# A change to a kernel

A Trainium2 kernel in raw Bass. Each change is traced through the code before it is run; then its result is given, and at the end why.

## The inputs

From the reference program:

~~~python
D_MODEL = 2048
BATCH = 1
SEQ = 128
DEPTH = 1
DEC_BATCH = 1
DEC_SEQ = 256
PAST_LEN = 128
GRID_W = 64
EPS = 1e-6
F32 = jnp.float32
SSD_HEADS = 16
SSD_HEADDIM = 64
SSD_INNER = SSD_HEADS * SSD_HEADDIM
SSD_GROUPS = 4
D_STATE = 64
CONV_W = 5
CHUNK = 128
XBC_DIM = SSD_INNER + 2 * SSD_GROUPS * D_STATE
N_HEADS = 16
KV_HEADS = 4
HEAD_DIM = 64
ATTN_INNER = N_HEADS * HEAD_DIM
KV_INNER = KV_HEADS * HEAD_DIM
Q_BLOCK = 128
ROPE_THETA = 10000.0
POOL_GROUPS = 4
POOL_INNER = 1024
POOL_GROUP_DIM = POOL_INNER // POOL_GROUPS
POOL_WINDOWS = (2, 4, 8, 16)
N_BRANCHES = 3
N_EXPERTS = 16
N_EXPERT_GROUPS = 4
EXPERTS_PER_GROUP = N_EXPERTS // N_EXPERT_GROUPS
TOP_K = 2
D_FF = 512
IN_SPLITS = (SSD_INNER, XBC_DIM, SSD_HEADS, SSD_HEADS, ATTN_INNER, KV_INNER, KV_INNER, POOL_INNER)
D_IN = SSD_INNER + XBC_DIM + 2 * SSD_HEADS + ATTN_INNER + 2 * KV_INNER + POOL_INNER + N_BRANCHES * D_MODEL
kernel_name = 'hybrid_dit_prefix_step'
~~~

The reference program's inputs, by name, type and shape:

~~~text
x_prompt: float32 [1, 128, 2048]
x_sample: float32 [1, 256, 2048]
cache_k: float32 [1, 1, 128, 4, 64]
cache_v: float32 [1, 1, 128, 4, 64]
state_ssd_fwd: float32 [1, 1, 16, 64, 64]
state_ssd_bwd: float32 [1, 1, 16, 64, 64]
c: float32 [1, 2048]
c_ctx: float32 [2048]
w_ada: float32 [1, 2048, 12288]
b_ada: float32 [1, 12288]
norm_mix: float32 [1, 2048]
norm_ffn: float32 [1, 2048]
w_in: float32 [1, 2048, 11296]
conv_w: float32 [1, 5, 1536]
conv_b: float32 [1, 1536]
a_log: float32 [1, 2, 16]
dt_bias: float32 [1, 2, 16]
d_skip: float32 [1, 16]
ssd_norm: float32 [1, 1024]
q_norm: float32 [1, 64]
k_norm: float32 [1, 64]
pool_w: float32 [1, 4, 256, 256]
pool_scale: float32 [1, 1024]
w_ssd_out: float32 [1, 1024, 2048]
w_attn_out: float32 [1, 1024, 2048]
w_pool_out: float32 [1, 1024, 2048]
w_out: float32 [1, 2048, 2048]
w_router: float32 [2048, 16]
b_router: float32 [16]
w_gate_ff: float32 [1, 16, 2048, 512]
w_up_ff: float32 [1, 16, 2048, 512]
w_down_ff: float32 [1, 16, 512, 2048]
norm_final: float32 [2048]
~~~

## The kernel

This version passes the check below. Parts that the changes do not touch are left out, as marked.

~~~python
import contextlib
import concourse.bass as bass
from concourse import mybir
from concourse.bass import ds
import numpy as np
F32 = mybir.dt.float32
F32R = mybir.dt.float32r
I32 = mybir.dt.int32
ACT = mybir.ActivationFunctionType
ALU = mybir.AluOpType
AX = mybir.AxisListType.X
P = 128
# ... lines 13 to 15 left out
T = T_CTX + T_LAT
# ... lines 17 to 21 left out
NCH = T // P
POOL_WINDOWS = (2, 4, 8, 16)
NE, NG = 16, 4
# ... lines 25 to 31 left out
ADA_START = [0, 4, 1, 5, 2, 6, 3, 7]
# ... lines 33 to 55 left out
class Net:
    def __init__(self, nc, io):
# ... lines 58 to 61 left out
        self.ident = sb("ident", [P, P], F32)
# ... lines 63 to 78 left out
        self.bank = [nc.alloc_psum_tensor(f"bank{i}", [P, 512], F32) for i in range(8)]
# ... lines 80 to 93 left out
        self.order += [pool + 4 * g + t for g in POOL_ORDER for t in range(4)] + list(range(pool + 2 * POOL_BLOCKS, out)) \
            + [out + 16 * (j // 8) + OUT_ORDER.index((kind, j % 8)) for kind, j in OUT_SLOTS]
# ... lines 96 to 121 left out
    def place(self, k):
# ... lines 123 to 135 left out
    def split_high(self, act, k):
        n = self.place(k)
# ... lines 138 to 140 left out
        self.nc.scalar.activation(self.whi[:, k % W, :], self.raw[:, n % R, :], ACT.Copy).then_inc(self.hi_done, 1)
    def split_low(self, dve, k):
        n = self.place(k)
# ... lines 144 to 176 left out
MERGE_ORDER = among(12, "ooaao" * 4)
OUT_ORDER = among(8, "aaoo" * 4)
OUT_OWN = 2 * KB
OUT_BETWEEN = (2, 5, 8, 11, 14, 17, 20, 23)
# ... lines 181 to 188 stand in the diff
MERGE_ADA_END = MERGE_ORDER.index(("ada", ADA_BODY - 1))
def cond_blocks(N, n, a, bank):
    for kk in range(2):
        k, c = 2 * a + kk, slice(kk * 512, kk * 512 + 512)
        j = slice(32 * (k % 4), 32 * (k % 4) + 32)
        last = N.nc.tensor.matmul(bank[j, :], N.cst[:, k, :], N.raw[:, n % R, c], start=(k < 4), stop=(k >= KB - 4))
    last.then_inc(N.ada_used, 1)
def part_add(N, eng, ops, i, body, n):
    a, kk, g = n // 4, n // 2 % 2, n % 2
    p, k = i + N.ada0, 2 * a + kk
    done = 32 * (p - PART_CHUNKS[0]) + n
    tile = N.tile(i, body, MERGE_ORDER.index(("ada", a)))
# ... lines 201 to 208 left out
def part_fold(N, pe, p):
    _s_row, s_fold, s_add = N.ada_sems
    pe.wait_ge(N.s_part, 32 * (p - PART_CHUNKS[0] + 1))
    pe.wait_ge(s_add, p)
    for q in range(4):
        for g in range(2):
            last = N.nc.tensor.matmul(N.bank[6][:, 2 * q + g:2 * q + g + 1], N.parts[:, p % N.parts.shape[1], g, q * P:q * P + P],
                                      N.ones[:, 0:1], start=True, stop=True)
    last.then_inc(s_fold, 1)
    N.folded = p + 1
def cond_fold(N, pe, p):
    s_row, s_fold, s_add = N.ada_sems
# ... lines 221 to 223 left out
    for q in range(4):
        last = N.nc.tensor.matmul(N.bank[6][:, 2 * q:2 * q + 2], N.ada_rows[:, q * P:q * P + P], N.cond_sum[:, :], start=True,
                                  stop=True)
    last.then_inc(s_fold, 1)
    N.folded = p + 1
def gap_fold(N, pe, i, rows):
# ... lines 230 to 236 stand in the diff
    _s_row, s_fold, s_add = N.ada_sems
    dve.wait_ge(s_fold, p + 1)
    N.nc.vector.tensor_tensor(N.mods[:, 4 * ch:4 * ch + 4, :], N.bank[bank][:, at:at + 8].rearrange("p (q g) -> p q g", g=2),
                              N.b_ada[:, 4 * ch:4 * ch + 4].unsqueeze(2).to_broadcast([P, 4, 2]), ALU.add).then_inc(s_add, 1)
def ada_product(N, pe, i, n, a):
    N.wait_landed(pe, n)
    if a == 0:
        pe.wait_ge(N.ada_sems[0], i + N.ada0 - N.by_dve)
    cond_blocks(N, n, a, N.bank[7])
def ada_row(N, act, i):
    act.wait_ge(N.ada_used, (i + N.ada0 + 1 - N.by_dve) * ADA_BODY)
    N.nc.scalar.activation(N.ada_rows[:, :], N.bank[7][:, :], ACT.Copy).then_inc(N.ada_sems[0], 1)
def ada_fold(N, pe, i):
    cond_fold(N, pe, i + N.ada0)
def ada_add(N, dve, i):
    cond_bias(N, dve, i + N.ada0, i + N.ada0)
# ... lines 253 to 270 left out
class Scan(Side):
    STEPS = 30
    def __init__(self, N):
        self.N = N
        S, keep, sem = N.S, N.keep, N.sem
# ... lines 276 to 279 left out
        after, N.at = N.at, S["xs_at"]
        S["hi"] = self.ohi = keep("ssd_out_hi", [P, 8, T], F32R)
        S["lo"] = self.olo = keep("ssd_out_lo", [P, 8, T], F32R)
        N.at = max(N.at, after)
# ... lines 284 to 295 left out
        N.at = csb_at
        self.dv, self.du, self.ds, self.dq, self.dp, self.dr, self.dsp = [
            keep("dt_" + n, [32, T], F32) for n in ("v", "u", "s", "q", "p", "r", "sp")]
        N.at = S["ptl_at"] = csb_at
        S["v"] = keep("v_heads", [P, 2, T], F32)
        N.at = N.merged_at
# ... lines 302 to 309 left out
        (self.s_ld, self.s_v, self.s_abs, self.s_exp, self.s_dtr, self.s_tp, self.s_dttok, self.s_aexp, self.s_atok, self.s_cs,
         self.s_cstok, self.s_rows, self.s_rowst, self.s_x2t, self.s_btok) = [
            sem("sc_" + n) for n in ("loads", "v", "abs", "exp", "dtr", "dtT", "dttok", "aexp", "atok", "cs", "cstok",
                                     "rows", "rows_stored", "xT", "btok")]
# ... lines 314 to 323 left out
    def rows(self, g):
# ... lines 325 to 354 left out
    def pe(self, pe):
        N, B, nc = self.N, self.N.bank, self.N.nc
# ... lines 357 to 359 left out
        for c in range(NCH):
            last = nc.tensor.transpose(B[7][:, c * 32:c * 32 + 32], self.dsp[:, c * P:(c + 1) * P], N.ident[0:32, 0:32])
# ... lines 362 to 377 left out
        for f in range(2):
            for i in range((4, 2)[f]):
                c, b = (2 * f + i // 2), 8 + i % 2
                last = nc.tensor.transpose(B[5 + f][:, i * P:i * P + P], xs[:, b, c * P:(c + 1) * P], N.ident[:, :])
            last.then_inc(self.s_x2t, 1)
        def turn(n):
# ... lines 384 to 387 left out
            for c in range(NCH):
                for i in range(2):
                    out = B[7][:, c * 256 + i * P:c * 256 + i * P + P] if c < 2 else B[4][:, 256 + i * P:256 + i * P + P]
                    last = nc.tensor.transpose(out, xs[:, 2 * g + i, c * P:(c + 1) * P], N.ident[:, :])
            last.then_inc(self.s_x2t, 1)
            if d == 0:
                rows, gg = self.rows(g), g // 2
# ... lines 395 to 401 left out
        for n, (g, d) in enumerate(self.steps):
            ec, xd, xdd, s1 = self.parts(n)
            rows, gg = self.rows(g), g // 2
# ... lines 405 to 438 left out
    def act(self, act):
        N, B, A = self.N, self.N.bank, self.N.nc.scalar.activation
# ... lines 441 to 450 left out
        A(self.dttok[:, :, :], B[7][:, 0:96], ACT.Copy).then_inc(self.s_dttok, 1)
        yield from hold(3)
        act.wait_ge(self.s_cs, 3)
        A(cstok[:, :, :], B[7][:, 128:224], ACT.Copy).then_inc(self.s_cstok, 1)
        A(N.rs_t[0:32, :], B[5][0:32, 0:T], ACT.Copy).then_inc(self.s_rows, 1)
        A(N.rs_v[0:32, :], B[6][0:32, 0:T], ACT.Copy).then_inc(self.s_rows, 1)
        yield from hold(self.STEPS - 15)
        act.wait_ge(self.s_x2t, 2)
        A(self.btok[:, 0:2, :], B[5][:, :], ACT.Copy).then_inc(self.s_btok, 1)
        A(self.btok[:, 2, :], B[6][:, 0:256], ACT.Copy).then_inc(self.s_btok, 1)
        act.wait_ge(self.s_cstok, 1)
        def states(n):
            g, d = self.steps[n]
            rows = self.rows(g)
            act.wait_ge(self.s_st, n + 1)
            A(self.stout[rows, g // 2, d, :], B[3][rows, 0:256], ACT.Copy).then_inc(self.s_stout, 1)
        for n, (g, d) in enumerate(self.steps):
            ec = self.ecs[n % 2]
            rows, row = self.rows(g), csb[:, n % 2]
# ... lines 470 to 472 left out
            A(ec[rows, :, :], csb[rows, n % 2, :, T_CTX:T], ACT.Exp).then_inc(self.s_ec, 1)
# ... lines 474 to 494 left out
        for b in range(8):
            act.wait_ge(self.s_norm, b + 1)
            A(self.ohi[:, b, :], z[:, b, :], ACT.Copy, scale=0.5).then_inc(self.s_ohi, 1)
            if b == 3:
                yield
    def dve(self, dve, st):
        N, B, V = self.N, self.N.bank, self.N.nc.vector
# ... lines 502 to 520 left out
        st.chain(V.scalar_tensor_tensor(out=dp[:, :], in0=dp[:, :], scalar=1.0, in1=ds_[:, :], op0=ALU.add, op1=ALU.mult))
        dve.wait_ge(self.s_v, 1)
        st.chain(V.tensor_scalar(dv[:, :], dv[:, :], 0.0, None, ALU.max))
        V.scalar_tensor_tensor(out=dsp[:, :], in0=dp[:, :], scalar=2.0, in1=dv[:, :], op0=ALU.mult, op1=ALU.add)\
# ... lines 525 to 528 left out
        V.scalar_tensor_tensor(out=cstok[:, :, :], in0=dttok[:, :, :], scalar=-1.0,
                               in1=self.aexp[:, :].unsqueeze(1).to_broadcast([P, NCH, 32]), op0=ALU.mult, op1=ALU.mult)\
# ... lines 531 to 541 left out
        for n, (g, d) in enumerate(self.steps):
            ec, xd, xdd, s1 = self.parts(n)
            rows, gg = self.rows(g), g // 2
# ... lines 545 to 547 left out
            pick = slice(0, 2) if d == 0 else slice(0, 3, 2)
# ... lines 549 to 583 left out
            V.tensor_tensor(s1[rows, :], s1[rows, :], B[4][rows, 0:256], ALU.add).then_inc(self.s_s1, 1)
            dve.wait_ge(self.s_s1, n + 1)
            V.tensor_tensor(ec[rows, :, :], ec[rows, :, :],
                            xs[rows, 10 + gg, T_CTX:T].unsqueeze(1).to_broadcast([64, 4, T_LAT]), ALU.mult).then_inc(self.s_cd, 1)
# ... lines 588 to 611 left out
def mix_phase(N):
# ... lines 613 to 616 left out
    rows = N.ada_rows = N.keep_top("ada_rows", [P, 512], F32)
    N.cond_sum = N.keep_top("cond_sum", [P, 2], F32)
    xt = N.xt = N.merged
    N.at = N.arena
    S = N.S = {}
# ... lines 622 to 629 left out
    N.at = S["xs_at"] - 4 * (PADW - 4) * 4
    acc = N.keep("conv_sums", [P, 2, PADW - 4], F32)
    th = N.keep("conv_tanh", [P, 2, PADW - 4], F32)
    N.at = S["q_at"]
    wdh = N.keep("w_dt_hi", [P, KB, P], F32R)
    wdl = N.keep("w_dt_lo", [P, KB, P], F32R)
    N.at = S["btok_at"]
# ... lines 637 to 653 left out
    N.ada_sems, N.ada0 = (s_row, s_fold, s_add), chunks
    scan.s_fin = s_fin
    N.evac, N.blk0 = sem("block_evacuated"), blocks
    N.gate_read, N.out_read, N.m0 = sem("gate_bank_read"), sem("out_bank_read"), 0
    B = N.bank
    with nc.Block() as block:
        @block.sync
        def _(sp):
# ... lines 662 to 664 left out
            sp.dma_start(N.ident[:, :], io.ident).then_inc(consts_in, 16)
# ... lines 666 to 692 left out
        def _(act):
# ... lines 694 to 698 left out
            def row_copy(p):
                act.wait_ge(N.ada_used, body * (p + 1))
                A(rows[:, :], B[p % 2][:, :], ACT.Copy).then_inc(s_row, 1)
# ... lines 702 to 727 left out
            def evacuate(b):
                act.wait_ge(N.used, 2 * b + 2)
                out = B[b % 2][:, 0:T]
                if b < zb:
                    act.wait_ge(s_conv, b + 1)
                    A(pad[:, b % 2, 2:2 + T_CTX], out[:, 0:T_CTX], ACT.Copy)
                    A(pad[:, b % 2, 6 + T_CTX:6 + T], out[:, T_CTX:T], ACT.Copy).then_inc(N.evac, 1)
                elif b < zb + 8:
# ... lines 736 to 739 left out
                    A(z[:, j, :], out, ACT.Copy).then_inc(N.evac, 1)
                else:
# ... lines 742 to 746 left out
                    A(q[:, j, :] if j < 8 else kf[:, j - 8, 0:T] if j < 10 else v[:, j - 10, :], out, ACT.Copy).then_inc(N.evac, 1)
            for s in range(2 * blocks):
                N.act_hi(act, 0, 0, tiles + s)
                if s == 0:
                    A(wdh[:, :, 0:32], wdt[:, :, :], ACT.Copy).then_inc(s_dhi, 1)
# ... lines 752 to 762 left out
        def _(dve):
# ... lines 764 to 774 left out
            V.reduce_sum(N.cond_sum[:, :], N.ident[:, :].rearrange("p (j c) -> p c j", j=4)[:, 0:2, :], AX).then_inc(s_sumsel, 1)
            def add(p):
                ch = ADA_START[p]
# ... lines 778 to 897 left out
def merge_phase(N, ohi, olo, first, name, side=None, lead=0, parts=None):
# ... lines 899 to 906 left out
    with nc.Block() as block:
# ... lines 908 to 916 left out
        def _(pool):
            side.pool(pool)
            if parts == "pool":
                for i in range(iters):
                    if i:
                        pool.wait_ge(N.ada_sems[1], N.ada0 + i)
# ... lines 923 to 1035 left out
class Attention(Side):
    def __init__(self, N):
        self.N = N
        S, keep, sem = N.S, N.keep, N.sem
        self.q, self.kf, self.v = S["q"], S["kf"], S["v"]
        N.at = S["ptl_at"]
        self.ptl = keep("probs_t_lat", [P, 2, 3, T_LAT], F32)
        end, N.at = N.at, S["ptl_at"] + 2 * T * 4
        self.sq = keep("head_squares", [P, 2, T], F32)
        N.at = max(N.at, end)
        self.vt = keep("v_tok", [P, 4, 256], F32)
        N.at = N.arena
# ... lines 1048 to 1050 left out
        end, N.at = N.at, at
        self.pr = keep("probs", [P, 4, T], F32)
        N.at = max(N.at, end)
# ... lines 1054 to 1086 left out
    def pe(self, pe):
        N, B, mm, units = self.N, self.N.bank, self.N.nc.tensor.matmul, self.units
# ... lines 1089 to 1119 left out
        for u in range(U + 3):
            w = u - 2
            if 0 <= w < U:
                pe.wait_ge(N.ada_sems[2], N.folded)
# ... lines 1124 to 1158 left out
    def act(self, act):
        N, B, A, units = self.N, self.N.bank, self.N.nc.scalar.activation, self.units
        U = len(units)
        for b in range(10):
# ... lines 1163 to 1165 left out
            if b == 2:
                act.wait_ge(self.s_vT, 2)
                A(self.vt[:, 0:2, :], B[2][:, :], ACT.Copy).then_inc(self.s_v, 1)
                A(self.vt[:, 2, :], B[3][:, 0:256], ACT.Copy).then_inc(self.s_v, 1)
# ... lines 1170 to 1172 left out
        for u in range(U + 4):
            w = u - 4
            if 0 <= w < U and units[w][1] == 2:
                act.wait_ge(self.s_pv, 2 * units[w][0] + 2)
                A(self.q[:, units[w][0], :], B[5][:, 0:T], ACT.Copy).then_inc(self.s_o, 1)
            w = u - 2
            if 0 <= w < U:
                j, t = units[w]
                for a in range(2):
# ... lines 1182 to 1184 left out
                    if t == 0:
                        A(self.ptc[:, a, :], B[(4, 6)[a]][:, 0:P], ACT.Copy).then_inc(self.s_pte, 1)
                    else:
                        A(self.ptl[:, a, :, (t - 1) * P:t * P], B[(4, 6)[a]][:, 0:T], ACT.Copy).then_inc(self.s_pte, 1)
# ... lines 1189 to 1199 left out
        N, B, V, units = self.N, self.N.bank, self.N.nc.vector, self.units
# ... lines 1201 to 1251 left out
class HeadsSplit(Side):
    def __init__(self, N):
        self.N = N
        N.at = N.arena
        self.s_hi, self.s_lo = N.sem("heads_hi"), N.sem("heads_lo")
    def act(self, act):
        S = self.N.S
        for j in range(8):
            self.N.nc.scalar.activation(S["hi"][:, j, :], S["q"][:, j, :], ACT.Copy).then_inc(self.s_hi, 1)
        yield
    def dve(self, dve, st):
        S = self.N.S
# ... lines 1264 to 1271 left out
class Pooling(Side):
# ... lines 1273 to 1275 left out
        self.N = N
        N.at = N.arena
        S = N.S = {}
# ... lines 1279 to 1291 left out
    def bank(self, i, e):
        return self.N.bank[2 + 2 * (i % 2) + e][:, 0:T]
# ... lines 1294 to 1301 left out
    def evacuate(self, act, b, done):
        N, (i, j) = self.N, divmod(b, 2)
# ... lines 1304 to 1308 left out
        for (lo, hi), o in zip(SEG, self.at):
            last = N.nc.scalar.activation(self.pad[:, i % 2, j, o:o + hi - lo], N.bank[b % 2][:, lo:hi], ACT.Copy)
        last.then_inc(N.evac, 1)
    def act(self, act):
        for u in range(self.STEPS):
            if u in self.HIGH:
                i = self.HIGH.index(u)
# ... lines 1316 to 1318 left out
                for e in range(2):
                    act.wait_ge(self.s_mm, 2 * i + e + 1)
                    self.N.nc.scalar.activation(self.ohi[:, 2 * g + e, :], self.bank(i, e), ACT.Copy,
                                                scale=self.psc[:, 2 * g + e:2 * g + e + 1]).then_inc(self.s_hi, 1)
            yield
    def dve(self, dve, st):
        V, N = self.N.nc.vector, self.N
# ... lines 1326 to 1344 left out
        def low(i):
            for e in range(2):
                b = 2 * POOL_ORDER[i] + e
                dve.wait_ge(self.s_hi, 2 * i + e + 1)
                V.scalar_tensor_tensor(out=self.olo[:, b, :], in0=self.bank(i, e), scalar=self.psc[:, b:b + 1],
                                       in1=self.ohi[:, b, :].bitcast(F32), op0=ALU.mult, op1=ALU.subtract).then_inc(self.s_lo, 1)
        dve.wait_ge(self.s_ld, 48)
        for u in range(self.STEPS):
            if u in self.SUMS:
                pooled(self.SUMS.index(u))
            if u in self.LOW:
                low(self.LOW.index(u))
            yield
    def pe(self, pe):
        for u in range(self.STEPS):
            if u in self.PRODUCTS:
                i = self.PRODUCTS.index(u)
# ... lines 1362 to 1367 left out
                for e in range(2):
                    for k in range(2):
                        last = self.N.nc.tensor.matmul(self.bank(i, e), self.pw[:, 2 * g + k, e * P:(e + 1) * P],
                                                       self.dif[:, i % 2, k, :], start=(k == 0), stop=(k == 1))
                    last.then_inc(self.s_mm, 1)
            if u == self.STEPS - 1:
                pe.wait_ge(self.s_lo, 2 * NG)
            yield
def split_merged_phase(N):
    nc = N.nc
    s_hi, s_lo, x_in = N.sem("merged_hi"), N.sem("merged_lo"), N.sem("x_again")
    with nc.Block() as block:
        @block.scalar
        def _(act):
            for b in range(4):
                nc.scalar.activation(N.hhi[:, 4 * b:4 * b + 4, :], N.merged[:, 4 * b:4 * b + 4, :], ACT.Copy, scale=0.5)\
# ... lines 1384 to 1408 left out
FF_ORDER = [(kind, j, u) for kind, j in (
    ("gate", 0), ("up", 0), ("gate", 1), ("down", 0), ("up", 1), ("gate", 2), ("down", 1), ("up", 2), ("gate", 3),
    ("up", 3), ("down", 2), ("down", 3)) for u in range(8)]
GATE_END = [FF_ORDER.index(("gate", j, 7)) for j in range(4)]
UP_END = [FF_ORDER.index(("up", j, 7)) for j in range(4)]
ACT_TR = [min(UP_END[j] + 5, FF_ORDER.index(("down", j, 0))) for j in range(4)]
OUT_SPLIT = [FF_ORDER.index(("down", 3, 2 * c + 1)) + 2 for c in range(3)]
LAST_SCATTER = {OUT_SPLIT[1]: (0, 1), OUT_SPLIT[2]: (2, 3)}
# ... lines 1417 to 1422 stand in the diff
    def __init__(self, N):
        sb, sem = N.keep, N.sem
        N.at, kept_top, N.top = N.arena, N.top, N.nc.sbuf_usable_end // 32 * 32
        N.gate_w = sb("half_gate_weights", [P, NCH, NE], F32)
        N.slot = sb("slot_in_group", [P, NCH, NG], F32)
        N.most = sb("most_in_group", [P, 1], I32)
        N.iota = sb("slot_numbers", [P, P], F32)
        self.sr = sb("slot_this_round", [P, NCH, NG], F32)
        self.gws = sb("slot_weights", [P, NG, 4], F32)
        self.gcur = sb("slot_weights_now", [P, 4], F32)
        pick_at = N.at
        self.pick = sb("pick", [P, NCH, NG, P], F32R)
        place_at = N.at = pick_at + KB * (P + NE) * 4
        self.place = sb("place", [P, NG + 1, T], F32R)
        after, N.at = N.at, pick_at
        self.turn = sb("ident_and_w_router", [P, KB, P + NE], F32)
        assert N.at <= place_at
        N.at = place_at
        self.lgp = sb("logit_parts", [P, NCH * NE, KB], F32)
# ... lines 1442 to 1444 left out
        N.at = place_at
        self.row3 = sb("cond_row_last", [P, 512], F32)
        N.at = place_at + NCH * NE * KB * 4
        self.row2 = sb("cond_row_before", [P, 512], F32)
# ... lines 1449 to 1456 left out
        after, N.at = N.at, at
# ... lines 1458 to 1462 left out
        N.at = at
        self.shift = sb("shift_rows", [P, 2, KB, P + NE], F32)
        self.u = sb("x_scaled", [P, KB, T], F32)
        assert N.at <= kept_top
        self.h = sb("h_by_token", [P, 4, 2, P + NE], F32)
        self.rows = sb("shift_turned", [32, P], F32)
        self.br = sb("b_router_sb", [P, NE], F32)
        self.before = sb("index_before", [P, 4, 4], F32)
        self.tri = sb("tri_upto", [P, P], F32)
        self.const = sb("logit_const_parts", [P, 2 * NE], F32)
        self.rv, self.ry, self.rt = [sb("root_" + n, [P, NCH], F32) for n in ("v", "y", "t")]
        self.lt, self.ex, self.sc, self.bi, self.wt = [
            sb("router_" + n, [P, NCH * NE], F32) for n in ("logits", "exp", "scores", "biased", "weights")]
        self.ah, self.af = sb("rank_ahead", [P, 12, 4, 4], F32), sb("rank_equal", [P, 12, 4, 4], F32)
        self.rk, self.sel = sb("rank_in_group", [P, 12, 4], F32), sb("selected", [P, 12, 4], F32)
        self.gs, self.gr, self.gb = [sb("group_" + n, [P, NCH, NG], F32) for n in ("score", "rank", "best")]
# ... lines 1479 to 1481 left out
        N.at, N.top = after, kept_top
        names = ("picked", "place_tr", "place", "weights", "weights_sb", "steps", "gathered", "pair", "gated", "tanh",
                 "silu", "act", "act_tr", "act_hi", "act_lo", "y_hi", "y_lo", "scattered", "x_added", "gate_now",
                 "squares", "sums", "y", "y_stored", "diagonal", "root")
        (self.s_pick, self.s_ptr, self.s_pl, self.s_w, self.s_ws, self.st_sem, self.s_ga, self.s_pr, self.s_gt, self.s_th,
         self.s_si, self.s_act, self.s_at, self.s_ah, self.s_al, self.s_yh, self.s_yl, self.s_sc, self.s_x,
         self.s_gc, self.s_sq, self.s_sum, self.s_y, self.s_out, self.s_diag, self.s_root) = [sem("ff_" + n) for n in names]
def out_phase(N, E):
    nc, io, xt, B, sem = N.nc, N.io, N.merged, N.bank, N.sem
    iters = KB // 4
    own = {s: N.tile0 + OUT_SLOTS.index(("own", s)) for s in range(OUT_OWN)}
    cond = {a: N.tile0 + OUT_SLOTS.index(("ada", a)) for a in range(iters * ADA_BODY)}
    ada0, rows0 = N.ada0, N.ada0 - N.by_dve
# ... lines 1495 to 1508 left out
    with nc.Block() as block:
        @block.sync
        def _(sp):
            for s in range(len(OUT_SLOTS) - GAP_PICK):
                N.load(sp, N.tile0 + s + R)
                if s == 1:
                    sp.dma_start(E.turn[:, :, P:P + NE], io.w_router[:, :, 0:NE]).then_inc(s_ld, 16)
# ... lines 1516 to 1518 left out
                if s == 4:
                    sp.wait_ge(s_rows, 1)
                    sp.dma_start(flat.rearrange("(q f) -> q f", f=P), E.rows[:, :]).then_inc(s_st, 16)
# ... lines 1522 to 1529 left out
        def _(pool):
            nc.gpsimd.memset(E.shift[:, :, :, P:P + NE], 0.0).then_inc(s_zero, 1)
        @block.scalar
        def _(act):
            A = nc.scalar.activation
            def of_block(m):
# ... lines 1536 to 1539 left out
                for g, (lo, hi) in enumerate(SEG):
                    A(E.u[:, m, lo:hi], xt[:, m, lo:hi], ACT.Copy, scale=N.mod_a[:, m, g:g + 1]).then_inc(s_u, 1)
            for s in range(OUT_OWN):
                if s + LEAD < OUT_OWN:
                    N.split_high(act, N.own(own[s]) + LEAD)
                if s == 1:
                    act.wait_ge(s_bt, 1)
                    A(E.rows[:, :], B[5][0:32, 0:P], ACT.Copy).then_inc(s_rows, 1)
# ... lines 1548 to 1550 left out
                if s == 3:
                    A(E.turn[:, :, 0:P], N.ident[:, :].unsqueeze(1).to_broadcast([P, KB, P]), ACT.Copy).then_inc(s_turn, 1)
                if s == 17:
                    act.wait_ge(s_cs, 1)
                    act.wait_ge(s_zero, 1)
                    A(E.shift[:, :, 0, P:P + NE], two(B[5][:, 0:2 * NE]), ACT.Copy).then_inc(s_cl, 1)
                if s == OUT_BETWEEN[-1] + 2:
                    act.wait_ge(N.ada_used, (rows0 + 1) * ADA_BODY)
                    A(N.ada_rows[:, :], B[7][:, :], ACT.Copy).then_inc(N.ada_sems[0], 1)
            of_block(KB - 1)
            act.wait_ge(N.used, N.own(own[OUT_OWN - 1]) + 1)
            for n, (q, c) in enumerate(units):
                if n == GAP_UNITS[ADA_BODY - 1] + 2:
                    act.wait_ge(N.ada_used, (rows0 + 2) * ADA_BODY)
                    act.wait_ge(N.ada_sems[1], ada0 + 1)
                    A(N.ada_rows[:, :], B[7][:, :], ACT.Copy).then_inc(N.ada_sems[0], 1)
                act.wait_ge(s_h, n + 1)
                A(N.hhi[:, 2 * q:2 * q + 2, c * P:(c + 1) * P], E.h[:, n % 4, :, 0:P], ACT.Copy).then_inc(s_hh, 1)
                A(E.lgp[:, c * NE:(c + 1) * NE, 2 * q:2 * q + 2].rearrange("p e a -> p a e"), E.h[:, n % 4, :, P:P + NE], ACT.Copy)\
# ... lines 1570 to 1573 left out
            A(E.row2[:, :], B[7][:, :], ACT.Copy).then_inc(N.ada_sems[0], 1)
        @block.vector
        def _(dve):
# ... lines 1577 to 1589 left out
            for s in range(OUT_OWN):
# ... lines 1591 to 1600 left out
                if s == 10:
                    dve.wait_ge(s_ld, 80)
                    for g in range(2):
                        V.tensor_tensor(E.lgp[:, g * NE:(g + 1) * NE, :].rearrange("p e k -> p k e"), E.turn[:, :, P:P + NE],
                                        shift[:, :, g:g + 1].to_broadcast([P, KB, NE]), ALU.mult).then_inc(s_cp, 1)
                    dve.wait_ge(s_cp, 2)
                    V.reduce_sum(E.const[:, :], E.lgp[:, 0:2 * NE, :], AX).then_inc(s_cp, 1)
# ... lines 1608 to 1620 left out
            for n, (q, c) in enumerate(units):
# ... lines 1622 to 1625 left out
                V.scalar_tensor_tensor(out=E.h[:, n % 4, :, :], in0=two(B[ring[q % 2][c]][:, 0:2 * (P + NE)]), scalar=E.ry[:, c:c + 1],
# ... lines 1627 to 1637 left out
            st.chain(V.tensor_tensor(bi[:, :].rearrange("p (c e) -> p c e", c=NCH), sc[:, :].rearrange("p (c e) -> p c e", c=NCH),
                                     E.br[:, :].unsqueeze(1).to_broadcast([P, NCH, NE]), ALU.add))
# ... lines 1640 to 1654 left out
            st.chain(V.tensor_tensor(N.gate_w[:, :, :], w3, E.den[:, :].unsqueeze(2).to_broadcast([P, NCH, NE]), ALU.mult))
# ... lines 1656 to 1659 left out
            st.chain(V.reduce_max(E.cm[:, :], B[0][:, 16:16 + NG], AX))
            st.chain(V.tensor_copy(N.most[:, :], E.cm[:, :]))
        @block.tensor
        def _(pe):
            mm = nc.tensor.matmul
            for s in range(OUT_OWN):
                if s % 2 == 0:
                    pe.wait_ge(s_x, s + 2)
                if s == OUT_BETWEEN[-1] + 4:
                    cond_fold(N, pe, ada0)
                N.pe_tile(pe, 0, 0, own[s] - N.tile0, B[s // 2 % 2][:, 0:T], N.hhi, N.hlo, 8 * (s % 2), KB)
                if s in OUT_BETWEEN:
                    ada_product(N, pe, 0, cond[OUT_BETWEEN.index(s)], OUT_BETWEEN.index(s))
                if s == 0:
                    nc.tensor.transpose(B[5][0:32, 0:P], shift.rearrange("p k g -> p (k g)"), N.ident[:, :]).then_inc(s_bt, 1)
                if s == 14:
                    pe.wait_ge(s_cp, 3)
                    pe.wait_ge(s_rows, 1)
                    mm(B[5][:, 0:2 * NE], N.ones[:, :], E.const[:, :], start=True, stop=True).then_inc(s_cs, 1)
            gap = iter([(a // ADA_BODY, a) for a in range(ADA_BODY, iters * ADA_BODY - GAP_PICK)])
# ... lines 1680 to 1683 left out
            for n, (q, c) in enumerate(units):
                bank = B[ring[q % 2][c]]
# ... lines 1686 to 1688 left out
                elif q == 1:
                    pe.wait_ge(s_cl, 1)
                    pe.wait_ge(N.ada_sems[2], ada0 + 1)
                    pe.wait_ge(s_x, 2 * KB + 4)
                for b in range(2):
                    last = mm(bank[:, b * (P + NE):(b + 1) * (P + NE)], E.u[:, 2 * q + b, c * P:(c + 1) * P], E.turn[:, 2 * q + b, :],
                              start=True, stop=True)
                last.then_inc(s_mm, 1)
                if n in GAP_UNITS:
# ... lines 1698 to 1704 left out
            for _ in range(GAP_ROUTER):
# ... lines 1706 to 1709 left out
            for c in range(NCH):
                for b in range(c + 1):
                    mm(B[0][:, c * NG:(c + 1) * NG], (E.tri if b == c else N.ones)[:, :], E.gb[:, b, :], start=(b == 0), stop=(b == c))
            for b in range(NCH):
                last = mm(B[0][:, 16:16 + NG], N.ones[:, :], E.gb[:, b, :], start=(b == 0), stop=(b == NCH - 1))
            last.then_inc(s_cu, 1)
    N.tile0 += len(OUT_SLOTS)
    N.top = nc.sbuf_usable_end // 32 * 32
# ... lines 1718 to 1724 left out
def expert_rounds(N, E):
    nc, B, body = N.nc, N.bank, NG // 2 * len(FF_ORDER)
    A, V = nc.scalar.activation, nc.vector
    first = N.tile0
    GL = len(FF_ORDER)
    rows_all = N.ada0 - N.by_dve + 4
    def paired(r, i):
        return (2 * r + i) * KB
    def scattered(g0, i, half):
        return (max(i * 2 + half - 1, 0) + g0) * KB
    def scaled(r, i, half, m):
        return ((NG - 1) * r + i * 2 + half - 1) * KB * 2 + 2 * m + 2
    with nc.Block() as block:
        @block.sync
        def _(sp):
            most = []
            def run(r):
                g0 = NG * r
                N.tile0 = first + 2 * body * r
                for n in range(N.tile0 if r else first + R - GAP_PICK, N.tile0 + R):
# ... lines 1745 to 1755 left out
        def _(act):
            most = []
            def run(r):
                g0 = NG * r
                N.tile0 = first + 2 * body * r
                def pair_in(n, k, bank):
                    act.wait_ge(E.s_ga, n + (k + 1))
                    A(E.pair[:, k, :, :, :].rearrange("p h g s -> p (h g s)"), B[bank][:, :], ACT.Copy).then_inc(E.s_pr, 1)
                def scale_block(n, m):
                    act.wait_ge(E.s_sc, n + (m + 1))
                    for g, (lo, hi) in enumerate(SEG):
                        A(B[6][:, lo:hi], B[6][:, lo:hi], ACT.Copy, scale=N.mods[:, 5 * KB + m, g:g + 1]).then_inc(E.s_gt, 1)
                def out_high(i, last_tile, c):
                    act.wait_ge(N.used, N.tiles_done(i, body, last_tile))
                    A(E.yhi[:, c * 512:(c + 1) * 512], B[2 + c][:, :], ACT.Copy).then_inc(E.s_yh, 1)
                def group(i, half):
                    for t in range(GL):
                        if i * body + half * GL + t + LEAD < 2 * body:
# ... lines 1774 to 1779 stand in the diff
                                act.wait_ge(E.s_si, i * 8 + ((g0 + half) * 4 + j + 1))
                                A(E.th[:, :], B[(0, 7)[j % 2]][:, :], ACT.Tanh, scale=0.5).then_inc(E.s_th, 1)
                            if t == ACT_TR[j]:
                                act.wait_ge(E.s_at, i * 8 + ((g0 + half) * 4 + j + 1))
                                A(E.ahi[j % 2][:, :], B[6][:, :], ACT.Copy).then_inc(E.s_ah, 1)
                        if i + half == 2 and t in OUT_SPLIT:
                            out_high(1, GL + t - 2, OUT_SPLIT.index(t))
                        for m in range(KB):
                            if t == SCATTER_AT[m] and i + half:
                                scale_block(scattered(g0, i, half), m)
                        for k, (bank, at) in enumerate(PICKS):
                            if t == at and i * 2 + half == 1:
                                pair_in(paired(r, 1), k, bank)
# ... lines 1793 to 1801 stand in the diff
                    N.split_high(act, N.own(N.tile0) + t)
                for k in range(KB):
                    pair_in(paired(r, 0), k, k % 3)
                for i in range(0, 2):
                    for half in range(2):
                        group(i, half)
                for m in range(KB):
                    if m == 2:
                        out_high(1, 2 * GL - 1, 3)
                    act.wait_ge(E.s_x, (NG - 1 + g0) * KB * 2 + 2 * m + 4)
# ... lines 1812 to 1818 left out
        def _(dve):
            most = []
            def run(r):
                g0 = NG * r
# ... lines 1823 to 1828 left out
                    V.sem_inc(E.s_x, 2)
                st = Steps(dve, E.st_sem)
                st.n = STEPS * r
                st.chain(V.tensor_scalar(E.sr[:, :, :], N.slot[:, :, :], float(-P * r), None, ALU.add))
                for g in range(NG):
# ... lines 1834 to 1842 stand in the diff
                                    ALU.subtract).then_inc(E.s_yl, 1)
                def add_block(n, m, bank=6):
                    if m == 0:
                        dve.wait_ge(E.s_x, n * 2 + 2)
                    dve.wait_ge(E.s_sc, n + (m + 1))
                    for g, (lo, hi) in enumerate(SEG):
                        x = N.merged[:, m, lo:hi]
                        V.scalar_tensor_tensor(out=x, in0=B[bank][:, lo:hi], scalar=N.mods[:, 5 * KB + m, g:g + 1],
                                               in1=x, op0=ALU.mult, op1=ALU.add).then_inc(E.s_x, 1)
                def add_scaled(i, half, m):
                    n = scattered(g0, i, half)
# ... lines 1854 to 1857 left out
                def silu(i, half, j):
                    n = (g0 + half) * 4 + j
# ... lines 1860 to 1863 left out
                def activate(i, half, j):
                    n = (g0 + half) * 4 + j
                    dve.wait_ge(E.s_si, i * 8 + (n + 2))
                    dve.wait_ge(N.used, N.tiles_done(i, body, half * GL + UP_END[j]))
                    V.scalar_tensor_tensor(out=E.act[:, :], in0=E.a1[:, :], scalar=E.gcur[:, j:j + 1], in1=B[1][:, :],
                                           op0=ALU.mult, op1=ALU.mult).then_inc(E.s_act, 1)
                def group(i, half):
                    for t in range(GL):
                        if i * body + half * GL + t + LEAD < 2 * body:
# ... lines 1873 to 1879 stand in the diff
                                .then_inc(E.s_gc, 1)
                            dve.wait_ge(E.s_gc, i * 2 + (g0 + half + 1))
                        for m in range(KB):
                            if t == SCATTER_AT[m] and i + half:
                                add_scaled(i, half, m)
                        for j in range(4):
                            if t == GATE_END[j] + 3:
                                silu(i, half, j)
                            if t == min(UP_END[j] + 2, ACT_TR[j]):
                                activate(i, half, j)
                            if t == ACT_TR[j]:
                                dve.wait_ge(E.s_ah, i * 8 + ((g0 + half) * 4 + j + 1))
                                V.tensor_tensor(E.alo[j % 2][:, :], B[6][:, :], E.ahi[j % 2][:, :].bitcast(F32), ALU.subtract)\
                                    .then_inc(E.s_al, 1)
                        if i + half == 2 and t in OUT_SPLIT:
                            out_low((NG - 1 + g0) * 4, OUT_SPLIT.index(t))
# ... lines 1896 to 1904 stand in the diff
                    most.append(dve.value_load(N.most[0:1, 0:1], min_val=0, max_val=T))
                for i in range(0, 2):
                    for half in range(2):
                        group(i, half)
                for m in range(4, KB):
                    if m == 7:
                        out_low((NG - 1 + g0) * 4, 3)
                    add_block((NG - 1 + g0) * KB, m, (6, 7)[m % 2])
                dve.wait_ge(E.s_sum, KB * (r + 1))
                one = N.ident[:, :].unsqueeze(1).to_broadcast([P, NCH, P])
# ... lines 1915 to 1927 left out
        def _(pe):
            most = []
            def run(r):
                g0 = NG * r
                N.tile0 = first + 2 * body * r
                def pick_block(i, k, bank):
                    for part, h in enumerate((N.hhi, N.hlo)):
                        for c in range(NCH):
                            last = nc.tensor.matmul(B[bank][:, part * 256:part * 256 + 256], h[:, k, c * P:(c + 1) * P],
                                                    E.pick[:, c, 2 * i:2 * i + 2, :].rearrange("p a s -> p (a s)"),
                                                    start=(c == 0), stop=(c == NCH - 1))
                    last.then_inc(E.s_ga, 1)
                def scatter(i, half, m, banks=(6,)):
                    n = scattered(g0, i, half)
                    if m % 4 == 0:
                        pe.wait_ge(E.s_yl, (i * 2 + (g0 + half - 1)) * 4 + (m // 4 + 1))
                    pe.wait_ge(E.s_x, n * 2 + max(2, 2 * m + 4 - 2 * len(banks)))
                    o, f = B[banks[m % len(banks)]][:, 0:T], slice(m * P, (m + 1) * P)
                    rhs = E.place[:, ds(i * 2 + half, 1), :].rearrange("p a t -> p (a t)")
# ... lines 1947 to 1957 left out
                    for kk in range(2):
                        (xh, _xl), w = parts(k0 + kk), slice(kk * 512, kk * 512 + 512)
                        ins = nc.tensor.matmul(out, xh, N.wlo[:, s, w], start=False, stop=(last and kk == 1))
                    ins.then_inc(N.used, 1)
                def of_group(half):
# ... lines 1963 to 1970 stand in the diff
                                scatter(i, half, m)
                        if i + half == 2:
                            for m in LAST_SCATTER.get(t, ()):
                                scatter(2, 0, m, (6, 7))
                        for jj in range(4):
                            if t == ACT_TR[jj]:
                                pe.wait_ge(E.s_x, scattered(g0, i, half) * 2 + (2 * sum(at < t for at in SCATTER_AT if i + half) + 2))
                                pe.wait_ge(E.s_act, i * 8 + ((g0 + half) * 4 + jj + 2))
                                for q in range(4):
                                    last = nc.tensor.transpose(B[6][:, q * P:(q + 1) * P], E.act[:, q * P:(q + 1) * P],
                                                               N.ident[:, :])
                                last.then_inc(E.s_at, 1)
                        for k, (bank, at) in enumerate(PICKS):
                            if t == at and i * 2 + half == 1:
                                if PICK_AFTER[k]:
                                    pe.wait_ge(E.s_pr, paired(r, 1) + PICK_AFTER[k])
                                else:
                                    pe.wait_ge(E.s_act, (g0 + half) * 4 + {0: 2, 7: 3, 1: 3}[bank] + 2)
                                pick_block(1, k, bank)
# ... lines 1990 to 1997 left out
                        else:
                            if u == 0:
                                pe.wait_ge(E.s_al, i * 8 + ((g0 + half) * 4 + j + 1))
                            if j == 0 and u % 2 == 0 and i + half:
                                pe.wait_ge(E.s_yl, (i * 2 + (g0 + half - 1)) * 4 + (u // 2 + 1))
                            elif j == 0 and u == 0 and r:
                                pe.wait_ge(E.s_yl, g0 * 4)
                            product(i, half * GL + t, B[2 + u // 2][:, :], of_act(j), 2 * (u % 2), j == 0 and u % 2 == 0,
                                    j == 3 and u % 2 == 1)
# ... lines 2007 to 2032 stand in the diff
                for m in range(4, KB + 2):
                    if m < KB:
                        scatter(2, 0, m, (6, 7))
                    for k in (0, 1, 2) if m == 4 else (m - 2,):
# ... lines 2037 to 2045 left out
    N.tile0 = first + 2 * body * NCH
def build(nc, io):
    N = Net(nc, io)
    mix_phase(N)
    attention = Attention(N)
    N.parts = N.keep_top("cond_parts", [P, 2, 2, 512], F32)
# ... lines 2052 to 2055 left out
    N.at = N.arena
    split_merged_phase(N)
    E = Experts(N)
# ... lines 2059 to 2070 left out
def lay_out(a):
# ... lines 2072 to 2088 left out
    gate, up, down = [[flat(blocks_b(w[e])) for e in range(NE)]
# ... lines 2090 to 2096 left out
    order = [{"gate": gate, "up": up, "down": down}[kind][4 * g + j][u] for g in range(NG) for kind, j, u in FF_ORDER]
# ... lines 2098 to 2119 left out
    n = dict(
        w_router=np.concatenate([a["w_router"], np.zeros((D, P - NE), f)], axis=1).reshape(KB, P, P).transpose(1, 0, 2),
        b_router=np.broadcast_to(a["b_router"], (P, NE)), iota=np.broadcast_to(np.arange(P, dtype=f), (P, P)),
        before=np.broadcast_to(np.tri(4, k=-1, dtype=f), (P, 4, 4)),
# ... lines 2124 to 2134 left out
        b_ada=by_block(a["b_ada"][0], 96), gains=gains, ident=np.eye(P, dtype=f),
# ... lines 2136 to 2163 left out
~~~

## The check

Each version is built for the chip and then run in the instruction-level simulator with its race detector on. The run must end, and the outputs must be finite and agree with the reference within bounds. A version can fail by a data race, a semaphore race, a deadlock, NaN or inf, wrong values, a read of memory that it has not written, or a refusal by the build. The simulator fills memory that was never written with NaN and refuses most reads of bytes that still belong to an earlier tile.

## Change 1, to the kernel above

~~~diff
--- before.py
+++ after.py
@@ -181,8 +181,8 @@
 OUT_SLOTS = sorted([("own", s) for s in range(OUT_OWN)] + [("ada", a) for a in range(ADA_BODY)],
                    key=lambda x: x[1] if x[0] == "own" else OUT_BETWEEN[x[1]] + 0.5) \
     + [("ada", a) for a in range(ADA_BODY, 4 * ADA_BODY)]
-GAP_UNITS = (0, 1, 4, 5, 7, 9, 11, 13, 17, 19, 21, 23)
-GAP_ROUTER, GAP_PICK = 8, 4
+GAP_UNITS = (0, 1, 3, 5, 7, 9, 10, 12, 14, 16, 18, 20, 22, 23)
+GAP_ROUTER, GAP_PICK = 6, 4
 PART_CHUNKS = (ADA_FIRST + 0, ADA_FIRST + 12)
 PART_TILES = (PART_CHUNKS[0] * ADA_BODY, PART_CHUNKS[1] * ADA_BODY)
 PART_STEPS = (2, 3, 3)
@@ -230,7 +230,7 @@
     s_row, s_fold, _s_add = N.ada_sems
     pe.wait_ge(s_row, N.ada0 - N.by_dve + i + 1)
     for q in range(4):
-        last = N.nc.tensor.matmul(N.bank[5][:, 8 * i + 2 * q:8 * i + 2 * q + 2], rows[:, q * P:q * P + P], N.cond_sum[:, :],
+        last = N.nc.tensor.matmul(N.bank[6][:, 8 * i + 2 * q:8 * i + 2 * q + 2], rows[:, q * P:q * P + P], N.cond_sum[:, :],
                                   start=True, stop=True)
     last.then_inc(s_fold, 1)
 def cond_bias(N, dve, p, ch, bank=6, at=0):
@@ -1417,6 +1417,7 @@
 LAST_ADD = {OUT_SPLIT[1]: (0,), OUT_SPLIT[1] + 1: (1,), OUT_SPLIT[2]: (2, 3)}
 SCATTER_AT = [4, 7, 12, 15, 23, 29, 32, 35, 38, 47, 53, 56, 59, 62, 71, 77]
 PICKS = [(0, 80), (0, 82)] + [((7, 1, 0)[p % 3], 83 + p) for p in range(13)] + [(1, 95)]
+FOLD_AT, TURN_AT, WEIGHTS_AT, PLACED = 1, 2, 4, (3, 4, 5, 6)
 PICK_AFTER = [max([0] + [q + 1 for q in range(p) if PICKS[q][0] == PICKS[p][0]]) for p in range(KB)]
 PICK_BANK0 = max(p + 1 for p in range(KB) if PICKS[p][0] == 0)
 class Experts:
@@ -1774,6 +1775,10 @@
                             N.act_hi(act, i, body, half * GL + t)
                         if t < 4 and i + half:
                             out_high(i, half * GL - 1, t)
+                        if i + half == 0 and t in PLACED:
+                            g = PLACED.index(t)
+                            act.wait_ge(E.s_ptr, NG * r + g + 1)
+                            A(E.place[:, g + 1, :], B[2 + g][:, 0:T], ACT.Copy).then_inc(E.s_pl, 1)
                         for j in range(4):
                             if t == GATE_END[j] + 2:
                                 act.wait_ge(N.used, N.tiles_done(i, body, half * GL + GATE_END[j]))
@@ -1793,9 +1798,6 @@
                 if r == 0:
                     act.wait_ge(N.ada_used, rows_all * ADA_BODY)
                     A(E.row3[:, :], B[7][:, :], ACT.Copy).then_inc(N.ada_sems[0], 1)
-                for g in range(NG):
-                    act.wait_ge(E.s_ptr, NG * r + g + 1)
-                    A(E.place[:, g + 1, :], B[g][:, 0:T], ACT.Copy).then_inc(E.s_pl, 1)
                 if r:
                     act.wait_ge(E.s_out, 80 * r)
                 for t in range(LEAD):
@@ -1834,9 +1836,10 @@
                     for c in range(NCH):
                         V.tensor_scalar(E.pick[:, c, g, :], N.iota[:, :], E.sr[:, c, g:g + 1], None, ALU.is_equal)\
                             .then_inc(E.s_pick, 1)
-                dve.wait_ge(E.s_w, r + 1)
-                for g in range(NG):
-                    V.tensor_copy(E.gws[:, g, :], B[4][:, g * NE + 4 * g:g * NE + 4 * g + 4]).then_inc(E.s_ws, 1)
+                def weights():
+                    dve.wait_ge(E.s_w, r + 1)
+                    for g in range(NG):
+                        V.tensor_copy(E.gws[:, g, :], B[6][:, 64 + g * NE + 4 * g:64 + g * NE + 4 * g + 4]).then_inc(E.s_ws, 1)
                 def out_low(n, c):
                     dve.wait_ge(E.s_yh, n + (c + 1))
                     V.tensor_tensor(E.ylo[:, c * 512:(c + 1) * 512], B[2 + c][:, :], E.yhi[:, c * 512:(c + 1) * 512].bitcast(F32),
@@ -1873,7 +1876,12 @@
                             N.dve_lo(dve, i, body, half * GL + t)
                         if t < 4 and i + half:
                             out_low((i * 2 + (g0 + half - 1)) * 4, t)
-                        if t == 5:
+                        if i + half == 0 and t == WEIGHTS_AT + 1:
+                            weights()
+                        if r + i + half == 0 and t == WEIGHTS_AT:
+                            for ch in range(1, 4):
+                                cond_bias(N, dve, N.ada0 + ch, N.ada0 + ch, 6, 8 * ch)
+                        if t == 6:
                             dve.wait_ge(E.s_act, i * 8 + ((g0 + half) * 4 + 1))
                             dve.wait_ge(E.s_ws, g0 + NG)
                             V.tensor_copy(E.gcur[:, :], E.gws[:, ds(i * 2 + half, 1), :].rearrange("p a c -> p (a c)"))\
@@ -1896,9 +1904,6 @@
                         if i + half == 2:
                             for m in LAST_ADD.get(t, ()):
                                 add_block((NG - 1 + g0) * KB, m, (6, 7)[m % 2])
-                if r == 0:
-                    for i in range(1, 4):
-                        cond_bias(N, dve, N.ada0 + i, N.ada0 + i, 5, 8 * i)
                 for t in range(LEAD):
                     N.split_low(dve, N.own(N.tile0) + t)
                 if r == 0:
@@ -1963,8 +1968,34 @@
                     return lambda k: (E.pair[:, k, 0, half, :], E.pair[:, k, 1, half, :])
                 def of_act(j):
                     return lambda k: (E.ahi[j % 2][:, k * P:(k + 1) * P], E.alo[j % 2][:, k * P:(k + 1) * P])
+                def beside_first_tiles(t):
+                    if t == FOLD_AT and r == 0:
+                        gap_fold(N, pe, 1, N.ada_rows)
+                        gap_fold(N, pe, 2, E.row2)
+                        gap_fold(N, pe, 3, E.row3)
+                    if t == TURN_AT:
+                        pe.wait_ge(E.s_pick, 12 * (r + 1))
+                        for g in range(NG):
+                            for c in range(NCH):
+                                last = nc.tensor.transpose(B[2 + g][:, c * P:(c + 1) * P], E.pick[:, c, g, :].bitcast(F32),
+                                                           N.ident[:, :])
+                            last.then_inc(E.s_ptr, 1)
+                    if t == WEIGHTS_AT:
+                        for g in range(NG):
+                            for c in range(NCH):
+                                last = nc.tensor.matmul(B[6][:, 64 + g * NE:64 + (g + 1) * NE], E.pick[:, c, g, :].bitcast(F32),
+                                                        N.gate_w[:, c, :], start=(c == 0), stop=(c == NCH - 1))
+                        last.then_inc(E.s_w, 1)
+                    if t == ACT_TR[0]:
+                        pe.wait_ge(E.s_ws, g0 + NG)
+                        if r == 0:
+                            pe.wait_ge(N.ada_sems[2], N.ada0 + 4)
+                    if t == FF_ORDER.index(("down", 0, 0)):
+                        pe.wait_ge(E.s_pl, g0 + NG)
                 def group(i, half):
                     for t, (kind, j, u) in enumerate(FF_ORDER):
+                        if i + half == 0:
+                            beside_first_tiles(t)
                         for m in range(KB):
                             if t == SCATTER_AT[m] and i + half:
                                 pe.wait_ge(E.s_al, i * 8 + ((g0 + half) * 4 + sum(at < t for at in ACT_TR)))
@@ -2007,26 +2038,11 @@
                 if r == 0:
                     for a in range(ADA_BODY - GAP_PICK, ADA_BODY):
                         ada_product(N, pe, 3, first - ADA_BODY + a, a)
-                    gap_fold(N, pe, 1, N.ada_rows)
-                    gap_fold(N, pe, 2, E.row2)
-                    gap_fold(N, pe, 3, E.row3)
-                pe.wait_ge(E.s_pick, 12 * (r + 1))
-                for g in range(NG):
-                    for c in range(NCH):
-                        last = nc.tensor.transpose(B[g][:, c * P:(c + 1) * P], E.pick[:, c, g, :].bitcast(F32), N.ident[:, :])
-                    last.then_inc(E.s_ptr, 1)
-                for g in range(NG):
-                    for c in range(NCH):
-                        last = nc.tensor.matmul(B[4][:, g * NE:(g + 1) * NE], E.pick[:, c, g, :].bitcast(F32), N.gate_w[:, c, :],
-                                                start=(c == 0), stop=(c == NCH - 1))
-                last.then_inc(E.s_w, 1)
-                pe.wait_ge(E.s_pl, g0 + NG)
+                pe.wait_ge(E.s_pick, 12 * r + 6)
                 for k in range(KB):
                     if k >= 3:
                         pe.wait_ge(E.s_pr, paired(r, 0) + k - 2)
                     pick_block(0, k, k % 3)
-                if r == 0:
-                    pe.wait_ge(N.ada_sems[2], N.ada0 + 4)
                 for i in range(0, 2):
                     for half in range(2):
                         group(i, half)
~~~

### Trace

1. The diff, hunk by hunk.
- `GAP_UNITS` grows from 12 to 14 entries and `GAP_ROUTER` goes from 8 to 6. This touches the spacing of the ada products in `out_phase`.
- `gap_fold` writes bank 6 instead of bank 5, columns `8*i+2*q`.
- New constants: `FOLD_AT`=1, `TURN_AT`=2, `WEIGHTS_AT`=4, `PLACED`=(3,4,5,6).
- ACT: the `E.place` copies move into group (0,0) and read `B[2+g]` (`s_ptr`, `s_pl`).
- DVE: the `gws` copies become `weights()` at t=5, reading `B[6][:, 64+...]`. `cond_bias` for chunks 1..3 moves to t=4 on bank 6. The `gcur` copy moves from t=5 to t=6.
- PE: `beside_first_tiles` holds the folds, the transposes into `B[2+g]`, the weight matmuls into `B[6][:, 64:128]` and three waits. The prologue's `s_pick` wait is now only `s_pick >= 12r+6`.

2. Gap counts. `ADA_BODY` = 8, since `OUT_BETWEEN` has 8 entries, and `iters` = 4.
- `gap` runs a = 8..27, which is 20 products. Old split 12+8 = 20, new split 14+6 = 20.
- The ACT row copy sits at `GAP_UNITS[7]+2`: 15 before, 14 now. The eighth product (a=15) issues at n=12, and the copy waits on `ada_used >= (rows0+2)*8`.
- The ninth product (a=16) restarts bank 7 at n=14. Before it was n=17, two units after the copy's unit; now it is the same unit. Its wait, on `s_row`, is in `ada_product`, which is called from left-out lines.
- Can that cycle? At n=14 ACT copies before `act.wait_ge(s_h, 15)`, and PE issues `s_mm` for unit 14 before the gap product. The fold needed by `ada_sems[1] >= ada0+1` was issued in the earlier loop. No cycle forms.

3. Pick wait. `s_pick` counts g outer, c inner, three per group. `pick_block(0,…)` reads `E.pick[:, c, 0:2, :]`, groups 0 and 1, which are increments 1..6. The wait `12r+6` covers exactly these. Groups 2 and 3 are first read at t=2, after `wait_ge(E.s_pick, 12*(r+1))`.

4. Indices in `FF_ORDER`: gate0 0-7, up0 8-15, gate1 16-23, down0 24-31. `UP_END[0]`=15, so `ACT_TR[0]` = min(20, 24) = 20.

5. Banks 2..5 at t=2.
- Bank 2 was last read by `pair_in` for k%3=2, last k=14, which makes `s_pr`=15. PE's last printed wait is at k=15, `s_pr >= 13`.
- Is k=14's read ordered before the transposes? The gate products at t=0 read `E.pair` and must follow `s_pr`. The same tile writes bank 0, read by k=15. That wait lies in lines 1990-1997, left out, so this point stays open.
- The later writer is down0 into `B[2+u//2]` from t=24, behind `pe.wait_ge(E.s_pl, g0+NG)`. All four ACT reads of banks 2..5 are done by then.
- ACT reads bank 2+g after `s_ptr >= g+1`, while PE writes bank 3+g and above. The banks differ.

6. Bank 6 in round 0, PE side.
- t=1: folds 1..3 write columns 8..31, with `s_fold` reaching ada0+2, +3, +4. Each fold waits on `s_row` only.
- t=4: twelve matmuls write columns 64..127, followed by one `s_w` increment.
- `start=(c==0)` clears the bank's bits, but the groups g run one after another, and earlier columns keep their data. The Trainium skill, PSUM — Partial Sum Buffer, states that the first-matmul flag clears bits and not data. The values in 8..31 therefore survive.
- t=20: transposes fill all of bank 6 after `s_ws >= 4` and `ada_sems[2] >= ada0+4`. Both DVE reads are closed against this write.

7. Bank 6 in round 0, DVE side. At t=4, `cond_bias` for ch=1 does `dve.wait_ge(s_fold, ada0+2)` and reads columns 8..15. Then ch=2 waits ada0+3 and reads 16..23, and ch=3 waits ada0+4 and reads 24..31.
- Can the ch=1 read overlap folds 2 and 3? DVE at t=4 first runs `N.dve_lo` for tile 4+`LEAD`, which waits, through ACT's `hi_done`, on ring slots freed by PE products. Those waits and `LEAD` are left out. The old code had these folds and bias reads on bank 5, but there the reads came after DVE's `s_w` wait, so that does not settle it.
- Is the DVE read at t=4 ordered against the PE's weight matmuls at t=4 in the same bank? The `WEIGHTS_AT` branch has no wait. In the old code the weights went to bank 4 and the folds to bank 5, so this pair is new.
- An indirect order would have to come from PE's earlier products. At t=4, `beside_first_tiles` runs before product 4, so PE has waited only for what products 0..3 need: the low halves of tiles 0..3. DVE produced those in the prologue (`range(LEAD)`) or at steps t ≤ 3, all before its t=4 `cond_bias`. So nothing makes PE wait for these reads.
- In the other direction, DVE's t=4 waits are `s_fold` (PE t=1) and, in `dve_lo` for tile 4+`LEAD`, the wait on `hi_done`, which ACT raises behind its slot wait. A ring with more slots than `LEAD` ties it to product 3 or earlier. `s_w` is awaited only at t=5, after the reads. No printed line makes DVE follow the weight matmuls.
- The two accesses are on all 128 partitions of bank 6 with disjoint columns. The Trainium skill, PSUM — Partial Sum Buffer, states that two engines on one bank and quadrant collide even at different addresses, and that guards go by bank. This is an unordered TensorE write against a VectorE read.

8. Remaining places.
- `weights()` waits `s_w >= r+1` and reads columns 64+20g..67+20g, at most 127, all written at t=4.
- `gcur` at t=6 waits `s_ws >= g0+4`, met at t=5 on the same queue. Its first use is `activate` at t=17.
- Deadlock: ACT at t=3 needs PE t=2, and PE t=2 needs only products 0 and 1, whose halves were split earlier. DVE t=5 needs PE t=4, which needs tiles up to 3. Neither loops back.
- `E.row3` aliases `place`: 2048 bytes against 1536 per slot, so it covers slot 0 and part of slot 1, and `row2` starts at byte 3072 (slot 2). The ACT place writes follow `s_ptr`. That increment comes from transposes issued after the folds, and the Trainium skill, TensorE: Matmul & The Clock Gate, states that matmuls complete in program order. The folds' reads precede the writes.
- Slot 0 of `place` is unused by the guarded scatter, which needs `i+half` > 0.
- Operands are fp32 PSUM reads on ACT and DVE, which is legal.

9. Weighing. Counts, values and progress hold on the printed lines. The fault found is the bank-6 pair at t=4 of round 0: PE weight matmuls against the DVE `cond_bias` reads, with no semaphore either way. It is structural, though it would be reported only if the detector tracks PSUM by bank, and a tight weight ring in unseen lines could hide an order. The open bank-2 point of step 5 comes earlier but rests on unseen lines and would fail the same way. The forecast is a data race.

Verdict before the run: it fails with a data race (chance of passing: 36 in 100).

### Result

The version failed with a data race.

~~~text
PsumBankConflict: PSUM bank conflict (core 0): DVE READ(bank6) and the earlier PE WRITE(bank6) both use PSUM bank 6, partitions 0-31, and nothing orders them: the earlier instruction is PE instruction #7291 and engine DVE is only synchronized with PE instructions through #7279.
Prior Instruction I-25439 :  PE Matmult out=[dt.float32@bank6_set+112:[[512, 128], [1, 16]]] in=[dt.float32@half_gate_weights_12870_set+32:[[48, 128], [1, 16]], dt.float32@pick_12877_set+1408:[[1536, 128], [1, 128]]] start_tensor_calc=False stop_tensor_calc=True tile_size=(128, 128) tile_position=(0, 0)  update:S[ff_weights]++1
Current Instruction I-21780 : DVE TensorTensor wait:S[ada_fold]>=22 out=[dt.float32@mods_51_set+168:[[192, 128], [1, 8]]] in=[dt.float32@bank6_set+8:[[512, 128], [1, 8]], dt.float32@b_ada_sb_65_set+84:[[96, 128], [1, 4], [0, 2]]] op=AluOpType.add  update:S[ada_add]++1
~~~

## Trying a fix

Step 7 found it: the message's PE #7291, last of twelve weight matmuls, meets `cond_bias` for `ada_fold` >= 22 with DVE synchronized through #7279. With both in bank 6, one side must wait; reading at `WEIGHTS_AT + 1`, after `weights()` has awaited `s_w`, needs no new PE wait.

~~~diff
--- before.py
+++ after.py
@@ -1879,5 +1879,5 @@
                         if i + half == 0 and t == WEIGHTS_AT + 1:
                             weights()
-                        if r + i + half == 0 and t == WEIGHTS_AT:
+                        if r + i + half == 0 and t == WEIGHTS_AT + 1:
                             for ch in range(1, 4):
                                 cond_bias(N, dve, N.ada0 + ch, N.ada0 + ch, 6, 8 * ch)
~~~

The three bias reads now follow `s_w`, hence the folds and all weight matmuls; columns 8 to 31 keep their data. The next printed PE write to bank 6, at `ACT_TR[0]`, already awaits `s_ws` and `ada0 + 4`. DVE waited for `s_w` at this step before, so no new cycle arises. The remaining risk is a later fault in left-out lines or a later round that the first report hid. Chance of passing: 80 in 100.

The patched version passed the check.

The pass confirms that reading behind `s_w` clears the reported pair, and no later fault showed in the simulator; the patched version was not run on a chip. The patch cures the fault with one changed step. It gives up the overlap of the three bias reads with the weight matmuls, and keeps the rest of the change. The wait on `ada_sems[2]` at `ACT_TR[0]` stays, and it holds the transposes into bank 6 behind those reads.

## Why change 1 failed

The rule is the one that step 7 cites from the Trainium skill, PSUM — Partial Sum Buffer: two engines that access one bank and quadrant at the same time collide even at disjoint columns, so an order is needed between them.

In the starting kernel the bias read bank 5 and the weights went to bank 4, so the pair shared no bank and needed no order between them.

On a chip (not run), an overlap would raise a collision error and could give the bias read wrong data.

The trace in hindsight. Step 7 decided it, naming the pair that the message reports. One phrase there is false: "PE has waited only for what products 0..3 need". PE also waited on `s_row` at t=1 and `s_pick >= 12` at t=2; neither follows the bias reads, so the finding stands. Step 8 makes the same slip in "PE t=2 needs only products 0 and 1": those two waits are needed as well, and both are met by work issued before the group loops, so no cycle forms. Step 1 counts three waits in `beside_first_tiles`; four `wait_ge` lines are printed there.

Steps 2, 5 and 7 rested partly on left-out lines. The patched version keeps `GAP_UNITS` and the `TURN_AT` transposes, so the doubts of steps 2 and 5 close in the simulator. The order through #7279 likely covers folds 2 and 3, which would close step 7's first question; in the patched version the wait on `s_w` covers them in any case. Step 9's doubts are settled: the detector tracks banks, and no hidden wait orders the pair.

To carry over. When a change puts two PSUM results into disjoint columns of one bank, check every new matmul into that bank against every read and write that another engine makes in the same bank and quadrant. A wait placed before a later writer does not protect an earlier one.
